# DeltaNet core: per-head-pair output norm and gate folded into the pair pipeline, with a new staging buffer and shared PSUM bank

A Trainium2 kernel in raw Bass, reviewed for correctness before it was run.

## The reference

~~~python
import math
import jax, jax.numpy as jnp
from jax import lax
import numpy as np
D_MODEL = 1024
BATCH = 1
SEQ = 128
DEPTH = 4
DEC_BATCH = 1
DEC_SEQ = 128
PAST_LEN = 128
GRID_W = 64
N_MIXERS = 3
N_DN = (DEPTH + 2) // 3
N_SC = (DEPTH + 1) // 3
N_NA = DEPTH // 3
N_DENSE = (DEPTH + 1) // 2
N_MOE = DEPTH // 2
DN_DK = 128
DN_DV = 128
DN_HEADS = D_MODEL // DN_DK
DN_CONV = 3
DN_CHUNK = 64
SC_CONV = 3
NA_HD = 64
NA_HEADS = D_MODEL // NA_HD
WIN_H = 8
WIN_W = 16
NA_QB = WIN_W
NA_KB = 2 * WIN_W
D_FF = 2816
N_EXPERTS = 8
TOP_K = 2
D_FF_EXPERT = 1408
EPS = 1e-6
NEG_INF = -1e30
kernel_name = "hybrid_diffusion_trunk_step"
def rms_norm(x, g):
    x32 = x.astype(jnp.float32)
    y = x32 * lax.rsqrt(jnp.mean(x32 * x32, axis=-1, keepdims=True) + EPS)
    return (y * g.astype(jnp.float32)).astype(x.dtype)
def l2_norm(x):
    x32 = x.astype(jnp.float32)
    return x32 * lax.rsqrt(jnp.sum(x32 * x32, axis=-1, keepdims=True) + EPS)
def modulate(x, g, shift, scale):
    return rms_norm(x, g) * (1 + scale) + shift
def conv_centred(x, w):
    k = w.shape[0]
    t = x.shape[1]
    p = k // 2
    xp = jnp.pad(x, ((0, 0), (p, p), (0, 0)))
    return sum(xp[:, j:j + t] * w[j] for j in range(k))
def chunk_gated_delta(q, k, v, g, beta, s0):
    b, h, t, dk = q.shape
    dv = v.shape[-1]
    c = DN_CHUNK
    n = t // c
    q = q.reshape(b, h, n, c, dk)
    k = k.reshape(b, h, n, c, dk)
    v = v.reshape(b, h, n, c, dv)
    g = jnp.cumsum(g.reshape(b, h, n, c), axis=-1)
    beta = beta.reshape(b, h, n, c)
    incl = jnp.tril(jnp.ones((c, c), dtype=bool))
    strict = jnp.tril(jnp.ones((c, c), dtype=bool), -1)
    diff = g[..., :, None] - g[..., None, :]
    decay = jnp.where(incl, jnp.exp(jnp.where(incl, diff, 0.0)), 0.0)
    kb = k * beta[..., None]
    a = jnp.where(strict, jnp.einsum('bhnid,bhnjd->bhnij', kb, k) * decay, 0.0)
    lower = a + jnp.eye(c, dtype=a.dtype)
    rhs = jnp.concatenate([v * beta[..., None], kb * jnp.exp(g)[..., None]], axis=-1)
    sol = lax.linalg.triangular_solve(lower, rhs, left_side=True, lower=True, unit_diagonal=True)
    u, w = sol[..., :dv], sol[..., dv:]
    qk = jnp.einsum('bhnid,bhnjd->bhnij', q, k) * decay
    def step(s, xs):
        q_c, k_c, u_c, w_c, g_c, qk_c = xs
        v_new = u_c - jnp.einsum('bhck,bhkv->bhcv', w_c, s)
        o_c = (jnp.einsum('bhck,bhkv->bhcv', q_c * jnp.exp(g_c)[..., None], s)
               + jnp.einsum('bhij,bhjv->bhiv', qk_c, v_new))
        g_last = g_c[..., -1:]
        s = (s * jnp.exp(g_last)[..., None]
             + jnp.einsum('bhck,bhcv->bhkv', k_c * jnp.exp(g_last - g_c)[..., None], v_new))
        return s, o_c
    xs = tuple(jnp.moveaxis(z, 2, 0) for z in (q, k, u, w, g, qk))
    s_final, o = lax.scan(step, s0, xs)
    o = jnp.moveaxis(o, 0, 2).reshape(b, h, t, dv)
    return o, s_final
def deltanet_mixer(h, s0, w_in, w_ab, conv_w, a_log, dt_bias, norm_g, w_out):
    b, t, _ = h.shape
    proj = h @ w_in
    qkv = jax.nn.silu(conv_centred(proj[..., :3 * D_MODEL], conv_w))
    z = proj[..., 3 * D_MODEL:]
    q, k, v = jnp.split(qkv, 3, axis=-1)
    def heads(x, d):
        return x.reshape(b, t, DN_HEADS, d).transpose(0, 2, 1, 3).astype(jnp.float32)
    q = l2_norm(heads(q, DN_DK)) * (DN_DK ** -0.5)
    k = l2_norm(heads(k, DN_DK))
    v = heads(v, DN_DV)
    ab = (h @ w_ab).astype(jnp.float32).reshape(b, t, 2, 2, DN_HEADS)
    g = -jnp.exp(a_log.astype(jnp.float32)) * jax.nn.softplus(ab[:, :, :, 0] + dt_bias.astype(jnp.float32))
    beta = jax.nn.sigmoid(ab[:, :, :, 1])
    g = g.transpose(0, 2, 3, 1)
    beta = beta.transpose(0, 2, 3, 1)
    s0 = s0.astype(jnp.float32)
    o_f, s_f = chunk_gated_delta(q, k, v, g[:, 0], beta[:, 0], s0[:, 0])
    def flip(x):
        return jnp.flip(x, axis=2)
    o_b, s_b = chunk_gated_delta(flip(q), flip(k), flip(v), flip(g[:, 1]), flip(beta[:, 1]), s0[:, 1])
    o = (o_f + flip(o_b)).transpose(0, 2, 1, 3)
    o = rms_norm(o, norm_g) * jax.nn.silu(z.reshape(b, t, DN_HEADS, DN_DV).astype(jnp.float32))
    out = o.reshape(b, t, D_MODEL).astype(h.dtype) @ w_out
    return out, jnp.stack([s_f, s_b], axis=1)
def shortconv_mixer(h, w_in, conv_w, w_out):
    bg, cg, u = jnp.split(h @ w_in, 3, axis=-1)
    return (bg * conv_centred(cg * u, conv_w)) @ w_out
def na_project(h, w_qkv, q_norm, k_norm):
    b, t, _ = h.shape
    q, k, v = jnp.split(h @ w_qkv, 3, axis=-1)
    def heads(x):
        return x.reshape(b, t, NA_HEADS, NA_HD).transpose(0, 2, 1, 3)
    return rms_norm(heads(q), q_norm), rms_norm(heads(k), k_norm), heads(v)
def merge_heads(o):
    b, h, t, d = o.shape
    return o.transpose(0, 2, 1, 3).reshape(b, t, h * d)
def na_context(h, w_qkv, q_norm, k_norm, w_out):
    q, k, v = na_project(h, w_qkv, q_norm, k_norm)
    s = jnp.einsum('bhqd,bhkd->bhqk', q, k).astype(jnp.float32) * (NA_HD ** -0.5)
    p = jax.nn.softmax(s, axis=-1).astype(v.dtype)
    o = jnp.einsum('bhqk,bhkd->bhqd', p, v)
    return merge_heads(o).astype(h.dtype) @ w_out, k, v
def na_latent(h, k_ctx, v_ctx, w_qkv, q_norm, k_norm, rpb, w_out):
    b, n, _ = h.shape
    rows = n // GRID_W
    kh = min(WIN_H, rows)
    ncb = GRID_W // NA_QB
    q, k, v = na_project(h, w_qkv, q_norm, k_norm)
    r = jnp.arange(rows)
    key_rows = jnp.clip(r - kh // 2, 0, rows - kh)[:, None] + jnp.arange(kh)
    c0 = jnp.arange(ncb) * NA_QB
    key_cols = jnp.clip(c0 - WIN_W // 2, 0, GRID_W - NA_KB)[:, None] + jnp.arange(NA_KB)
    q_cols = c0[:, None] + jnp.arange(NA_QB)
    col_start = jnp.clip(q_cols - WIN_W // 2, 0, GRID_W - WIN_W)[..., None]
    col_ok = (key_cols[:, None, :] >= col_start) & (key_cols[:, None, :] < col_start + WIN_W)
    mask = jnp.broadcast_to(col_ok[:, :, None, :], (ncb, NA_QB, kh, NA_KB)).reshape(ncb, NA_QB, kh * NA_KB)
    idx = (key_rows[:, None, :, None] * GRID_W + key_cols[None, :, None, :]).reshape(rows, ncb, kh * NA_KB)
    k_blk = jnp.take(k, idx, axis=2)
    v_blk = jnp.take(v, idx, axis=2)
    q_blk = q.reshape(b, NA_HEADS, rows, ncb, NA_QB, NA_HD)
    dr = key_rows - r[:, None] + (WIN_H - 1)
    dc = jnp.clip(key_cols[:, None, :] - q_cols[:, :, None] + (WIN_W - 1), 0, 2 * WIN_W - 2)
    bias = rpb[:, dr[:, None, None, :, None], dc[None, :, :, None, :]]
    bias = bias.reshape(NA_HEADS, rows, ncb, NA_QB, kh * NA_KB).astype(jnp.float32)
    scale = NA_HD ** -0.5
    s_loc = jnp.einsum('bhrcqd,bhrckd->bhrcqk', q_blk, k_blk).astype(jnp.float32) * scale + bias
    s_loc = jnp.where(mask, s_loc, NEG_INF)
    s_ctx = jnp.einsum('bhrcqd,bhld->bhrcql', q_blk, k_ctx).astype(jnp.float32) * scale
    p = jax.nn.softmax(jnp.concatenate([s_loc, s_ctx], axis=-1), axis=-1)
    nloc = kh * NA_KB
    o = (jnp.einsum('bhrcqk,bhrckd->bhrcqd', p[..., :nloc].astype(v.dtype), v_blk)
         + jnp.einsum('bhrcql,bhld->bhrcqd', p[..., nloc:].astype(v_ctx.dtype), v_ctx))
    o = o.reshape(b, NA_HEADS, n, NA_HD)
    return merge_heads(o).astype(h.dtype) @ w_out
def dense_ffn(h, w_gu, w_down):
    g, u = jnp.split(h @ w_gu, 2, axis=-1)
    return (jax.nn.silu(g) * u) @ w_down
def moe_ffn(h, router, w_gu, w_down):
    logits = (h @ router).astype(jnp.float32)
    top_v, top_i = lax.top_k(logits, TOP_K)
    w = jax.nn.softmax(top_v, axis=-1)
    combine = jnp.sum(jax.nn.one_hot(top_i, N_EXPERTS, dtype=jnp.float32) * w[..., None], axis=-2)
    gu = jnp.einsum('btd,edf->btef', h, w_gu)
    g, u = jnp.split(gu, 2, axis=-1)
    act = jax.nn.silu(g) * u * combine[..., None].astype(h.dtype)
    return jnp.einsum('btef,efd->btd', act, w_down)
def setup_inputs(seed: int = 0) -> dict:
    key = jax.random.key(seed)
    ks = iter(jax.random.split(key, 48))
    f32 = jnp.float32
    D = D_MODEL
    def nrm(shape, s):
        return jax.random.normal(next(ks), shape, f32) * s
    def gain(shape):
        return 1.0 + nrm(shape, 0.05)
    x_prompt = nrm((BATCH, SEQ, D), 1.0)
    x_sample = nrm((DEC_BATCH, DEC_SEQ, D), 1.0)
    state_dn = nrm((DEC_BATCH, N_DN, 2, DN_HEADS, DN_DK, DN_DV), 0.1)
    cache_na_k = nrm((DEC_BATCH, N_NA, NA_HEADS, PAST_LEN, NA_HD), 1.0)
    cache_na_v = nrm((DEC_BATCH, N_NA, NA_HEADS, PAST_LEN, NA_HD), 1.0)
    c = nrm((DEC_BATCH, D), 1.0)
    c_ctx = nrm((D,), 1.0)
    ada_w = nrm((DEPTH, D, 6 * D), D ** -0.5)
    ada_b = nrm((DEPTH, 6 * D), 0.02)
    norm_mix = gain((DEPTH, D))
    norm_ffn = gain((DEPTH, D))
    dn_w_in = nrm((N_DN, D, 4 * D), D ** -0.5)
    dn_w_ab = nrm((N_DN, D, 4 * DN_HEADS), D ** -0.5)
    dn_conv = nrm((N_DN, DN_CONV, 3 * D), DN_CONV ** -0.5)
    dn_a_log = jnp.log(jax.random.uniform(next(ks), (N_DN, 2, DN_HEADS), f32, 1.0, 16.0))
    dt = jnp.exp(jax.random.uniform(next(ks), (N_DN, 2, DN_HEADS), f32, math.log(1e-3), math.log(1e-1)))
    dn_dt_bias = dt + jnp.log(-jnp.expm1(-dt))
    dn_norm = gain((N_DN, DN_DV))
    dn_w_out = nrm((N_DN, D, D), D ** -0.5)
    sc_w_in = nrm((N_SC, D, 3 * D), D ** -0.5)
    sc_conv = nrm((N_SC, SC_CONV, D), SC_CONV ** -0.5)
    sc_w_out = nrm((N_SC, D, D), D ** -0.5)
    na_w_qkv = nrm((N_NA, D, 3 * D), D ** -0.5)
    na_q_norm = gain((N_NA, NA_HD))
    na_k_norm = gain((N_NA, NA_HD))
    na_rpb = nrm((N_NA, NA_HEADS, 2 * WIN_H - 1, 2 * WIN_W - 1), 0.1)
    na_w_out = nrm((N_NA, D, D), D ** -0.5)
    ff_w_gu = nrm((N_DENSE, D, 2 * D_FF), D ** -0.5)
    ff_w_down = nrm((N_DENSE, D_FF, D), D_FF ** -0.5)
    moe_router = nrm((N_MOE, D, N_EXPERTS), D ** -0.5)
    moe_w_gu = nrm((N_MOE, N_EXPERTS, D, 2 * D_FF_EXPERT), D ** -0.5)
    moe_w_down = nrm((N_MOE, N_EXPERTS, D_FF_EXPERT, D), D_FF_EXPERT ** -0.5)
    return {
        "x_prompt": x_prompt, "x_sample": x_sample,
        "state_dn": state_dn, "cache_na_k": cache_na_k, "cache_na_v": cache_na_v,
        "c": c, "c_ctx": c_ctx,
        "ada_w": ada_w, "ada_b": ada_b, "norm_mix": norm_mix, "norm_ffn": norm_ffn,
        "dn_w_in": dn_w_in, "dn_w_ab": dn_w_ab, "dn_conv": dn_conv, "dn_a_log": dn_a_log,
        "dn_dt_bias": dn_dt_bias, "dn_norm": dn_norm, "dn_w_out": dn_w_out,
        "sc_w_in": sc_w_in, "sc_conv": sc_conv, "sc_w_out": sc_w_out,
        "na_w_qkv": na_w_qkv, "na_q_norm": na_q_norm, "na_k_norm": na_k_norm,
        "na_rpb": na_rpb, "na_w_out": na_w_out,
        "ff_w_gu": ff_w_gu, "ff_w_down": ff_w_down,
        "moe_router": moe_router, "moe_w_gu": moe_w_gu, "moe_w_down": moe_w_down,
    }
def reference(x_prompt, x_sample, state_dn, cache_na_k, cache_na_v, c, c_ctx,
              ada_w, ada_b, norm_mix, norm_ffn,
              dn_w_in, dn_w_ab, dn_conv, dn_a_log, dn_dt_bias, dn_norm, dn_w_out,
              sc_w_in, sc_conv, sc_w_out,
              na_w_qkv, na_q_norm, na_k_norm, na_rpb, na_w_out,
              ff_w_gu, ff_w_down, moe_router, moe_w_gu, moe_w_down):
    xp = x_prompt
    xs = x_sample
    new_dn, new_k, new_v = [], [], []
    for i in range(DEPTH):
        m_ctx = jnp.split(jax.nn.silu(c_ctx) @ ada_w[i] + ada_b[i], 6, axis=-1)
        m_lat = [z[:, None, :] for z in jnp.split(jax.nn.silu(c) @ ada_w[i] + ada_b[i], 6, axis=-1)]
        hp = modulate(xp, norm_mix[i], m_ctx[0], m_ctx[1])
        hs = modulate(xs, norm_mix[i], m_lat[0], m_lat[1])
        kind = i % N_MIXERS
        j = i // N_MIXERS
        if kind == 0:
            wts = (dn_w_in[j], dn_w_ab[j], dn_conv[j], dn_a_log[j], dn_dt_bias[j], dn_norm[j], dn_w_out[j])
            s_zero = jnp.zeros((xp.shape[0], 2, DN_HEADS, DN_DK, DN_DV), jnp.float32)
            yp, st = deltanet_mixer(hp, s_zero, *wts)
            ys, _ = deltanet_mixer(hs, state_dn[:, j], *wts)
            new_dn.append(st)
        elif kind == 1:
            yp = shortconv_mixer(hp, sc_w_in[j], sc_conv[j], sc_w_out[j])
            ys = shortconv_mixer(hs, sc_w_in[j], sc_conv[j], sc_w_out[j])
        else:
            yp, kc, vc = na_context(hp, na_w_qkv[j], na_q_norm[j], na_k_norm[j], na_w_out[j])
            ys = na_latent(hs, cache_na_k[:, j], cache_na_v[:, j], na_w_qkv[j], na_q_norm[j],
                           na_k_norm[j], na_rpb[j], na_w_out[j])
            new_k.append(kc)
            new_v.append(vc)
        xp = xp + m_ctx[2] * yp
        xs = xs + m_lat[2] * ys
        hp = modulate(xp, norm_ffn[i], m_ctx[3], m_ctx[4])
        hs = modulate(xs, norm_ffn[i], m_lat[3], m_lat[4])
        f = i // 2
        if i % 2 == 0:
            fp = dense_ffn(hp, ff_w_gu[f], ff_w_down[f])
            fs = dense_ffn(hs, ff_w_gu[f], ff_w_down[f])
        else:
            fp = moe_ffn(hp, moe_router[f], moe_w_gu[f], moe_w_down[f])
            fs = moe_ffn(hs, moe_router[f], moe_w_gu[f], moe_w_down[f])
        xp = xp + m_ctx[5] * fp
        xs = xs + m_lat[5] * fs
    return (xp, xs, jnp.stack(new_dn, axis=1), jnp.stack(new_k, axis=1), jnp.stack(new_v, axis=1))
_drawn_inputs = setup_inputs
def setup_inputs(seed=0):
    import zlib
    import numpy as np
    out = dict(_drawn_inputs(seed))
    spreads = {}
    factors = {'na_q_norm': 7.883, 'na_rpb': 8.0}
    for name, (base, spread) in spreads.items():
        noise = np.random.default_rng([zlib.crc32(name.encode()), seed]).standard_normal(out[name].shape)
        drawn = base * np.exp(spread * noise) if base else spread * noise
        out[name] = __import__('jax').numpy.asarray(drawn.astype(out[name].dtype))
    for name, factor in factors.items():
        out[name] = (out[name] * factor).astype(out[name].dtype)
    return out
~~~

## The kernel before

This version passed the check below.

Parts that the change does not touch are left out, as marked.

~~~python
from contextlib import ExitStack
import numpy as np
import concourse.bass as bass
from concourse import mybir
ALU = mybir.AluOpType
ACT = mybir.ActivationFunctionType
AX = mybir.AxisListType
F32 = mybir.dt.float32
P = 128
DM = 1024
KC = DM // P
T = 128
NT = 2 * T
DEPTH = 4
H = 8
NH = 16
HD = 64
DFF, DFE, NE, TOP_K = 2816, 1408, 8, 2
N_PAR = 12 + 8 + 3 + 4
GRID_W, WIN_H, WIN_W = 64, 8, 16
EPS = 1e-6
NEG = -1e30
SLOTS = 11
SLOT = 3072
SCR = {"dn": 5, "na": 3}
LEV = 6
HB = 64
CAP, SMALL_CAP, BLK, GW, DW = 96, 64, 32, 384, 256
STEPS, QUARTER = 3, 256
EXTRA = 5
NARROW = NE - 1
ROUND_CAP = [CAP, SMALL_CAP, CAP, SMALL_CAP, CAP, SMALL_CAP, CAP] + [P] * (1 + EXTRA + 1)
COLS = NE + EXTRA + 1
RND = NE + EXTRA
assert len(ROUND_CAP) == COLS
CAND = 3 * NE
KIND = ["dn", "sc", "na", "dn"]
C_ID, C_ONE, C_TF, C_TB, C_BLK, C_NAM, C_IDC, C_LEV = 0, 128, 256, 384, 512, 640, 768, 832
C_RK = C_LEV + LEV * 2 * HB
C_CAP = C_RK + NE * NE
C_RCAP = C_CAP + 2 * P
NCONST = C_RCAP + COLS
# ... lines 43 to 68 left out
N_IN = {"dn": 16, "sc": 12, "na": 12}
ADA_K, ADA_T = KC, 3
ADA_N = ADA_K * ADA_T
EARLY, GATES, CORE, NA_IN, NA_GATES = 8, 16, 48, 8, 16
# ... lines 73 to 131 left out
PLAN = Plan()
DN_LAYERS = [l for l in range(DEPTH) if KIND[l] == "dn"]
def trunk(nc, a, outs):
    y_p, y_s, new_dn, new_k, new_v = outs
    with ExitStack() as ctx:
        def sb(name, shape):
            return ctx.enter_context(nc.sbuf_tensor(name, shape, F32))
        def sem(name):
            return ctx.enter_context(nc.semaphore(name))
# ... lines 141 to 155 left out
        ps = ctx.enter_context(nc.psum_tensor("ps", [P, 8, 512], F32))
        y_rows = nc.dram_tensor("y_rows", (RND * P, DM), F32, kind="Internal").ap()
        rpad = nc.dram_tensor("rpb_rows", (NH * 3, GRID_W * 127), F32, kind="Internal").ap()
# ... lines 159 to 257 left out
        PAIRS, ZB = H // 2, 1
        PANELS = [{1: 5, 8: 1, 9: 1, 10: 1, 12: 1, 13: 1, 14: 1, 15: 1}]
# ... lines 260 to 268 left out
        NA_ACC = 7
        NA_PANELS = [2, 2, 2, 2, 0, 3, 3, 2, 0, 0]
        NA_DONE, NA_TURN = (3, 7), (4, 8)
        assert sum(NA_PANELS) == NA_GATES
        SMALL = {0: 48, 1: 64, 3: 112}
        FFN0 = {0: 0, 2: 22}
        FB = [0, 1, 7]
        GU_FREE = {0: 1, 1: 2, 4: 3, 5: 4, 2: 5, 3: 6, 6: 5, 7: 6}
        DN_FREE = {8: 2, 9: 3, 10: 4}
        GATE, UP, GATE_D, UP_D = [0, 4, 6], [1, 5, 7], 2, 3
        PG, PU = [0, 2, 0], [1, 3, 1]
        D_PARTS = {1: [(0, 0, 0, 256), (1, 256, 0, 128)], 2: [(1, 0, 128, 128), (2, 128, 0, 256)]}
        D_AT = {(9, 0): (1, 0), (10, 0): (1, 1), (9, 1): (1, 2), (10, 1): (2, 0), (9, 2): (2, 1), (10, 2): (2, 2)}
        ROWS = [64, 64, 64, 64, 73, 24, 2, 73]
# ... lines 283 to 301 left out
        def AT(l, p): return scratch(l, 2560 * p, 4, P)
        def QD(l, p): return scratch(l, 2560 * p + 512, 4, P)
        def TT(l, p): return scratch(l, 2560 * p + 1024, 4, P)
        def UT(l, p): return scratch(l, 2560 * p + 1536, 2, 4, HB)
        def MM(l, p): return scratch(l, 2560 * p + 2048, 4, P)
        def MW(l, p): return scratch(l, 2560 * p + 2048, 4, HB)
        def S0(l): return scratch(l, 10240, 2, H, P)
        def STG(l, p): return scratch(l, 12288 + 256 * p, 2, P)
        def QE(l, p): return scratch(l, 12800 + 256 * p, 2, P)
        def R0(l, p): return scratch(l, 13824 + 256 * p, 2, P)
        def VS(l, p): return scratch(l, 14848 + 256 * p, 2, P)
        def ROWS512(l, core=False):
            if KIND[l] == "na" and not core:
                return scratch(l, 4096, 512)
            return hT[:, 4:6, :].rearrange("p k n -> p (k n)") if core else scratch(l, 4608, 512)
        def CB(l, b): return scratch(l, 520 * b, 2, 2, 130)
        def CY(l, b): return scratch(l, 1040 + 512 * b, 2, NT)
        def SQ(l, b): return scratch(l, (7168 if KIND[l] == "na" else 2560) + 512 * b, 512)
        def RS(l, b): return scratch(l, (8192 if KIND[l] == "na" else 3584) + 512 * b, 512)
        def SS(p): return scratch(2, 4096 + 768 * p, 2, 384)
        def PT(p): return scratch(2, 5632 + 768 * p, 2, 384)
        kctok, vctx, kctxT = scratch(2, 0, NH * HD), scratch(2, 1024, NH, HD), scratch(2, 2048, KC, P)
        ktok_na = scratch(2, 3072, NH * HD)
        def pair(t, w):
            return t[:, 2 * w:2 * w + 2, :].rearrange("p c n -> p (c n)")
        block = ctx.enter_context(nc.Block())
        @block.sync
        def _(sp):
            sp.dma_start(cst[:, 0:C_TF], a["consts"][:, 0:C_TF]).then_inc(consts_in, 16)
            sp.dma_start(xtok[:, 0, :], a["x_prompt"][0]).then_inc(x_in, 16)
            sp.dma_start(xtok[:, 1, :], a["x_sample"][0]).then_inc(x_in, 16)
# ... lines 333 to 337 left out
            def free(kind, m):
# ... lines 339 to 350 left out
                else:
                    sp.wait_ge(d_mix, 4 if m == 0 else 12)
                    for out in state_out:
                        sp.wait_ge(out, 64 if m == 0 else 128)
# ... lines 355 to 448 left out
        def _(po):
# ... lines 450 to 470 left out
            def dn_states(l):
# ... lines 472 to 477 left out
                for h in range(H):
                    po.wait_ge(a_o, H * i + h + 1)
                    po.dma_start(new_dn[0, j, :, h].rearrange("d k v -> k d v"), STG(l, h % 2)) \
                        .then_inc(state_out[h % 2], 16)
# ... lines 482 to 539 left out
        def _(pe):
# ... lines 541 to 555 left out
            ada_next, ada_turned = [0], [0]
            def ada_turn(tr, buf):
                t = ada_turned[0]
                ada_turned[0] += 1
# ... lines 560 to 599 left out
            def out_proj(l):
                def mixed(k):
                    if KIND[l] == "na":
                        pe.wait_ge(a_mix, k + 1)
                    elif k % 2 == 0:
                        pe.wait_ge(d_mix, MIX0[l] + k // 2 + 1)
                pe.wait_ge(d_ar, ada_turned[0])
                for i in range(4):
                    if i >= 2:
                        pe.wait_ge(d_x, 8 * l + i - 1)
                    project(PLAN.first[l]["out"][i], i % 2, mixT, mixed=mixed if i == 0 else None)
            def sums(l, w, src_bank, mat):
                pe.wait_ge(a_l2sq, L20[l] + w + 1)
                if w >= 2:
                    pe.wait_ge(a_l2n, L20[l] + w - 1)
                mm(ps[:, src_bank, :], mat, SQ(l, w % 2)).then_inc(p_l2, 1)
            def deltanet(l):
                i = DN_LAYERS.index(l)
                pe.wait_ge(consts_in, 32)
                u = PLAN.first[l]["in"]
                def gates_in():
                    pe.wait_ge(small_in, SMALL[l])
                    for g in range(2):
                        for k in range(KC):
                            mm(ps[:, 6, 32 * g:32 * g + 32], hT[:, k, g * P:(g + 1) * P], wab[:, k, :],
                               k == 0, k == KC - 1)
                    mm(ps[:, 6, 64:96], ones[0:1, :], arow[0:1, :]).then_inc(p_ab, 1)
                def v_turned(m):
                    pe.wait_ge(a_sl, SL0[l] + 12)
# ... lines 629 to 634 left out
                def gates_sums():
                    pe.wait_ge(d_gate, 3 * i + 2)
                    if l == 0:
                        pe.wait_ge(d_ar, ada_turned[0])
                    for d in range(2):
                        mm(ps[:, 6, 16 * d:16 * d + 16], tri[d], sv(G_, 32)[:, 16 * d:16 * d + 16])
                    mm(ps[:, 6, 32:64], ones, sv(G_, 32)).then_inc(p_ab, 1)
                def k_turned(m):
                    pe.wait_ge(d_vt, VT0[l] + 4)
                    pe.wait_ge(d_l2, L20[l] + 6 + 2 * m)
                    for c in range(4):
                        ins = pe.transpose(ps[:, 4 + m, c * P:(c + 1) * P], kT[:, 4 * m + c, 0:P], ident)
# ... lines 647 to 676 left out
                k_turned(1)
                pe.wait_ge(d_ar, ada_turned[0])
                pe.wait_ge(s0_in, 32 * (i + 1))
                pe.wait_ge(d_kt, KT0[l] + 2)
# ... lines 681 to 686 left out
                def s_gc(h, w, hd, X, Y):
                    if h < 2:
                        pe.wait_ge(d_gate, 3 * i + 3)
                    if h >= 4:
                        pe.wait_ge(a_o, hd - 3)
                    for c, d, g in combos():
                        k = (2 * d + g) * H + h
                        ins = pe.transpose(cols(X, c), sv(GC, 32)[:, k:k + 1].to_broadcast([P, P]), ident)
                    ins.then_inc(p_gc, 1)
                def s_kk(h, w, hd, X, Y):
                    if h >= 2:
                        pe.wait_ge(a_ut, nth(hd - 2, LEV - 1, LEV))
                    for g in range(2):
                        q, kk = qT[:, h, g * P:(g + 1) * P], kT[:, h, g * P:(g + 1) * P]
                        mm(cols(Y, g), kk, kk)
                        ins = mm(cols(Y, 2 + g), kk, q)
                    ins.then_inc(p_kk, 1)
                def s_ks(j):
                    if j == 0 or l == 0:
                        pe.wait_ge(d_ar, ada_turned[0])
                    for h in (2 * j, 2 * j + 1):
                        for d in range(2):
                            ins = mm(cols(ZB, 2 * (h % 2) + d), kT[:, h, P:NT], S0(l)[:, d, h, :])
                    ins.then_inc(p_ks, 1)
                def blocks():
                    for c in range(4):
                        for b in range(2):
                            yield c, slice(HB * b, HB * b + HB)
                def utps(Y, half, c, r):
                    x = HB * (4 * half + c)
                    return ps[r, Y, x:x + HB]
                def s_t(h, w, hd, X, Y):
                    pe.wait_ge(d_qd, hd + 1)
                    pe.wait_ge(a_qe, hd + 1)
                    t = UT(l, w)[:, 1]
                    for c, r in blocks():
# ... lines 723 to 725 left out
                    ins.then_inc(p_ut, 1)
                def s_w(lev):
                    def f(h, w, hd, X, Y):
                        pe.wait_ge(a_ut, nth(hd, lev - 1, LEV))
                        for c, r in blocks():
                            ins = mm(ps[r, X, HB * c:HB * c + HB], AT(l, w)[r, c, r], UT(l, w)[r, 0, c, :])
                        ins.then_inc(p_w, 1)
                    return f
                def s_ut(lev):
                    def f(h, w, hd, X, Y):
                        pe.wait_ge(d_m, nth(hd, lev - 1, LEV - 1))
                        last = lev == LEV - 1
                        if not last:
                            for c, r in blocks():
# ... lines 740 to 746 left out
                def s_y(h, w, hd, X, Y):
                    pe.wait_ge(a_ut, nth(hd, LEV - 1, LEV))
                    pe.wait_ge(d_r0, hd + 1)
                    for c, r in blocks():
                        v = vtok[:, h, 0, :] if c % 2 == 0 else R0(l, w)[:, c // 2, :]
                        ins = mm(ps[r, X, c * P:(c + 1) * P], UT(l, w)[r, 1, c, :], v[r, :], c == 0, False,
                                 skip_group_check=True)
                    ins.then_inc(p_y, 1)
                lo, hi = slice(0, HB), slice(HB, P)
                half = [(0, lo, hi), (2, hi, lo), (1, lo, hi), (3, hi, lo)]
                def s_z(j):
                    last = head(l, j, 1)[2] + 1
                    pe.wait_ge(d_r0, last + (2 if j + 1 < PAIRS else 0))
                    if l == 0:
                        pe.wait_ge(d_ar, ada_turned[0])
                    pe.wait_ge(a_y, last)
                    for p in range(2):
                        w = head(l, j, p)[1]
                        for c, src, dst in half:
                            ins = mm(ps[dst, ZB, (2 * p + c % 2) * P:(2 * p + c % 2 + 1) * P], AT(l, w)[src, c, dst],
                                     MM(l, w)[src, c, :])
                    ins.then_inc(p_z, 1)
                def s_tz(h, w, hd, X, Y):
                    pe.wait_ge(a_z, hd + 1)
                    for c, src, dst in half:
                        ins = mm(ps[dst, X, c * P:(c + 1) * P], UT(l, w)[dst, 1, c, :], TT(l, w)[dst, c, :], False,
                                 True, skip_group_check=True)
                    ins.then_inc(p_tz, 1)
                def s_o(h, w, hd, X, Y):
                    pe.wait_ge(d_v, hd + 1)
                    for g in range(2):
                        terms = [(MM(l, w)[:, 2 * d + g, :], QD(l, w)[:, 2 * d + g, :]) for d in range(2)]
                        if g == 1:
                            terms += [(S0(l)[:, d, h, :], QE(l, w)[:, d, :]) for d in range(2)]
                        for t, (x, y) in enumerate(terms):
                            mm(cols(X, g), x, y, t == 0, t == len(terms) - 1)
                    for d in range(2):
                        ins = mm(cols(X, 2 + d), ktok[:, h, :], VS(l, h % 2)[:, d, :])
                    ins.then_inc(p_o, 1)
                def panels(j, x):
                    for _ in range(PANELS[j].get(x, 0) if l == 0 and j < PAIRS else 0):
                        ada(0)
                def turn(j, when):
                    if l == 0 and j in when:
                        pe.wait_ge(d_r0, head(l, j, 1)[2] + 1)
                        ada_turn(ZB, ROWS512(l, True))
                def both(step, j):
                    for p in range(2):
                        step(*head(l, j, p))
                both(s_gc, 0)
                for j in range(PAIRS + 1):
                    new, old = j < PAIRS, j > 0
                    if new:
                        both(s_kk, j)
                        s_ks(j)
                        panels(j, 1)
                    if old:
                        both(s_y, j - 1)
                        s_z(j - 1)
                    if new:
                        s_t(*head(l, j, 0))
                    if old:
                        panels(j, 3)
                        both(s_tz, j - 1)
                        panels(j, 4)
                    if new:
                        s_t(*head(l, j, 1))
                    if old:
                        both(s_o, j - 1)
                        panels(j, 5)
                    for lev in range(1, LEV if new else 1):
                        both(s_w(lev), j)
                        panels(j, 5 + 2 * lev)
                        both(s_ut(lev), j)
                        if lev in (1, 3):
                            turn(j, TURN_UT1 if lev == 1 else TURN_UT3)
                        panels(j, 6 + 2 * lev)
                        if lev == LEV - 2 and j + 1 < PAIRS:
                            both(s_gc, j + 1)
                if l == 0:
                    ada_turn(ZB, ROWS512(l, True))
                for m in range(4):
                    sums(l, 8 + m, 2 + m % 2, ones)
            def shortconv(l):
                u = PLAN.first[l]["in"]
                for n in range(12):
                    j, part = n // 3, n % 3
                    if n >= 2:
                        m = n - 2
                        if m % 3 == 2:
                            pe.wait_ge(d_prod, m // 3 + 1)
                        else:
                            pe.wait_ge(a_pj, PJ0[l] + 2 * (m // 3) + m % 3 + 1)
                    project(u[n], n % 2, hT, 2 * l if n == 0 else None)
                pe.wait_ge(a_pj, PJ0[l] + 8)
            def attention(l):
                u = PLAN.first[l]["in"]
                for w in range(12):
                    if w >= 2:
                        pe.wait_ge(a_pj, PJ0[l] + w - 1)
                    project(u[w], w % 2, hT, 2 * l if w == 0 else None)
                    if 1 <= w <= NA_IN:
                        ada(2, 3, ROWS512(l))
                ada_turn(3, ROWS512(l))
                pe.wait_ge(ctx_in, 32)
                for m in range(2):
# ... lines 853 to 857 left out
                for m in range(4):
# ... lines 859 to 864 left out
                    ins.then_inc(p_vt, 1)
                pe.wait_ge(d_ar, ada_turned[0])
                for w in range(8):
                    sums(l, w, 2 + w % 2, blk64)
                pe.wait_ge(d_vt, VT0[l] + 4)
                pe.wait_ge(d_l2, L20[l] + 8)
                for m in range(2):
                    for c in range(4):
# ... lines 873 to 875 left out
                pe.wait_ge(d_kt, KT0[l] + 2)
                pe.wait_ge(d_ar, ada_turned[0])
                def scores(j):
                    if j >= 2:
# ... lines 880 to 910 left out
                for x in range(KC + 2):
# ... lines 912 to 917 left out
                    if x in NA_TURN:
                        ada_turn(NA_ACC, ROWS512(l, True))
                        pe.wait_ge(d_ar, ada_turned[0])
                    if x >= 2:
                        values(x - 2)
            done = [0]
            def experts(l):
# ... lines 925 to 941 left out
                mm(ps[:, 3, 0:16], tri[0], sv(SEL, 16), True, False, skip_group_check=True)
                mm(ps[:, 3, 8:16], ones, sel[:, 0, :], False, True, skip_group_check=True).then_inc(moe["p_rt"], 1)
                mm(ps[:, 0, 0:8], ones, sel[:, 0, :], True, False)
                mm(ps[:, 0, 0:8], ones, sel[:, 1, :], False, True).then_inc(moe["p_rt"], 1)
                def gather(half):
                    for c in range(4):
# ... lines 948 to 1253 left out
        def _(act):
# ... lines 1255 to 1265 left out
            def norm(s):
                act.preload_act_table_set("natural_log_exp_and_others")
                for b in range(4):
# ... lines 1269 to 1272 left out
                    else:
                        act.wait_ge(d_pro, 4)
                    f(hT[:, 2 * b:2 * b + 2, :], xT[:, 2 * b:2 * b + 2, :], ACT.Square).then_inc(a_sq, 1)
                act.wait_ge(p_ss, s + 1)
                link(f(rstd[:], ps[:, 7, 0:NT], ACT.Ln, scale=1.0 / DM, bias=eps[:, 0:1]))
                f(rstd[:], rstd[:], ACT.Exp, scale=-0.5).then_inc(a_rs, 1)
                l, m = s // 2, s % 2
                for k in range(KC):
                    act.wait_ge(d_nx, 4 * s + k // 2 + 1)
                    f(hT[:, k, P:NT], mixT[:, k, P:NT], ACT.Identity, scale=gscs[:, l, m, k, 1:2],
                      bias=mods[:, l, 24 * m + k, 1:2]).then_inc(a_h, 1)
            def groups(l, srcs, w0, scale, ready):
                n = len(srcs)
                def square(w):
                    ready(w)
                    if w >= 2:
                        act.wait_ge(p_l2, L20[l] + w0 + w - 1)
                    f(SQ(l, (w0 + w) % 2), srcs[w], ACT.Square).then_inc(a_l2sq, 1)
                act.preload_act_table_set("natural_log_exp_and_others")
                square(0)
                for w in range(n):
                    if w + 1 < n:
                        square(w + 1)
                    v = w0 + w
                    act.wait_ge(p_l2, L20[l] + v + 1)
                    if v >= 2:
                        act.wait_ge(d_l2, L20[l] + v - 1)
                    f(RS(l, v % 2), ps[:, 2 + v % 2, :], ACT.Ln, scale=scale, bias=eps[:, 0:1]).then_inc(a_l2n, 1)
                    act.wait_ge(a_l2n, L20[l] + v + 1)
                    f(RS(l, v % 2), RS(l, v % 2), ACT.Exp, scale=-0.5).then_inc(a_l2r, 1)
            def deltanet(l):
                i = DN_LAYERS.index(l)
# ... lines 1305 to 1323 left out
                link(f(sv(EX, 32), sv(AU, 32), ACT.Exp, scale=-1.0))
                f(sv(LN1, 32), sv(EX, 32), ACT.Ln, bias=ones[:, 0:1]).then_inc(a_gate, 1)
                groups(l, [pair(qT, w) for w in range(4)] + [pair(kT, w) for w in range(4)], 0, 1.0,
                       lambda w: act.wait_ge(a_sl, SL0[l] + 12) if w == 0 else None)
                act.wait_ge(d_gate, 3 * i + 3)
                f(sv(EG, 32), sv(GC, 32), ACT.Exp)
                f(sv(KD, 32), sv(TG, 32), ACT.Exp).then_inc(a_gate, 1)
                for m in range(4):
                    act.wait_ge(d_z, 4 * i + m + 1)
# ... lines 1333 to 1336 left out
                def s_qe(h, w, hd, X, Y):
                    act.wait_ge(d_dec, hd + 1)
                    f(flat(TT(l, w)), flat(TT(l, w)), ACT.Exp).then_inc(a_dec, 1)
                    f(QE(l, w), ps4(X)[:, 1:4:2, :], ACT.Exp).then_inc(a_qe, 1)
                def s_ut(lev):
                    def g(h, w, hd, X, Y):
                        act.wait_ge(p_ut, nth(hd, lev, LEV))
                        first = 256 if lev == LEV - 1 else 0
                        last = 256 if lev == 0 else 512
                        f(UT(l, w).rearrange("p u c n -> p (u c n)")[:, first:last], ps[:, Y, first:last],
                          ACT.Copy).then_inc(a_ut, 1)
                    return g
                def s_y(h, w, hd, X, Y):
                    act.wait_ge(p_y, hd + 1)
                    f(flat(MM(l, w)), ps[:, X, :], ACT.Copy).then_inc(a_y, 1)
                def s_z(h, w, hd, X, Y):
                    p = h % 2
                    act.wait_ge(p_z, hd // 2 + 1)
                    f(TT(l, w)[HB:P, 0:2, :], ps4(ZB)[HB:P, 2 * p:2 * p + 2, :], ACT.Copy, scale=-1.0)
                    f(TT(l, w)[0:HB, 2:4, :], ps4(ZB)[0:HB, 2 * p:2 * p + 2, :], ACT.Copy, scale=-1.0) \
                        .then_inc(a_z, 1)
                def s_o(h, w, hd, X, Y):
                    act.wait_ge(p_o, hd + 1)
                    if hd >= 2:
                        act.wait_ge(state_out[h % 2], 16 * (hd // 2))
                    f(mixT[:, h, :], ps[:, X, 0:NT], ACT.Copy)
                    f(flat(STG(l, h % 2)), ps[:, X, NT:2 * NT], ACT.Copy).then_inc(a_o, 1)
                def both(step, j):
                    for p in range(2):
                        step(*head(l, j, p))
                both(s_qe, 0)
                for j in range(PAIRS + 1):
                    if j > 0:
                        both(s_y, j - 1)
                        both(s_z, j - 1)
                    if j < PAIRS:
                        both(s_ut(0), j)
                    if j > 0:
                        both(s_o, j - 1)
                    for lev in range(1, LEV if j < PAIRS else 1):
                        if lev == LEV - 1 and j + 1 < PAIRS:
                            both(s_qe, j + 1)
                        both(s_ut(lev), j)
                groups(l, [pair(mixT, m) for m in range(4)], 8, 1.0 / P,
                       lambda w: act.wait_ge(a_o, H * (i + 1)) if w == 0 else None)
            def shortconv(l):
                u = PLAN.first[l]["in"]
                for j in range(4):
                    if j >= 2:
                        act.wait_ge(d_mix, MIX0[l] + j - 1)
                    for part, t in ((0, sc_b), (1, sc_c)):
                        act.wait_ge(unit_done, u[3 * j + part] + 1)
                        f(t[:, j % 2].rearrange("p c n -> p (c n)"), ps[:, (3 * j + part) % 2, :],
                          ACT.Copy).then_inc(a_pj, 1)
            def attention(l):
                u = PLAN.first[l]["in"]
                dest = [pair(t, w) for t in (qT, kT, mixT) for w in range(4)]
                for w in range(12):
                    act.wait_ge(unit_done, u[w] + 1)
                    f(dest[w], ps[:, w % 2, :], ACT.Copy).then_inc(a_pj, 1)
                groups(l, [pair(qT, w) for w in range(4)] + [pair(kT, w) for w in range(4)], 0, 1.0 / HD,
                       lambda w: act.wait_ge(a_pj, PJ0[l] + 12) if w == 0 else None)
                def expo(j):
                    p = j % 2
# ... lines 1401 to 1403 left out
                    for hh in range(2):
                        for m, (x, y) in enumerate(((0, 2 * P), (2 * P, 3 * P))):
                            ins = f(SS(p)[:, hh, x:y], ps[:, 2 * p + hh, x:y], ACT.Exp,
                                    bias=sv(MX4, 32)[:, 8 * p + 2 * m + hh:8 * p + 2 * m + hh + 1],
                                    accum_out=sv(MX4, 32)[:, 8 * p + 4 + 2 * m + hh:8 * p + 5 + 2 * m + hh])
                    ins.then_inc(a_exp, 1)
# ... lines 1410 to 1412 left out
                def mixed(j):
                    act.wait_ge(p_av, j + 1)
                    f(mixT[:, j, :], ps[:, 6, 0:NT], ACT.Copy).then_inc(a_mix, 1)
                for x in range(KC + 2):
                    if x >= 2:
# ... lines 1418 to 1423 left out
            def experts(l):
                i, q0 = l // 2, done[0]
                act.wait_ge(moe["d_lg"], i + 1)
                f(sv(CMB, 16), sv(CMB, 16), ACT.Exp).then_inc(moe["a_lg"], 1)
                for m in range(0, 4, 2):
                    act.wait_ge(moe["p_ht"], 4 * i + m + 1)
# ... lines 1430 to 1570 left out
        def _(dve):
# ... lines 1572 to 1580 left out
            for b in range(4):
                dve.wait_ge(p_pro, b + 1)
                cp(pair(xT, b), ps[:, 2 + b, :]).then_inc(d_pro, 1)
            dve.wait_ge(p_pro, 5)
            cp(sv(LG, 16), ps[:, 1, 0:16]).then_inc(d_pro, 1)
# ... lines 1586 to 1593 left out
            def ada_rows(acc, buf):
# ... lines 1595 to 1597 left out
                cp(buf, ps[:, acc, :]).then_inc(d_ae, 1)
            def modulation(tr):
                i = ada_in[0]
                ada_in[0] += 1
# ... lines 1602 to 1605 left out
                got = ps[:, tr, :].rearrange("p (s q r) -> p s q r", s=4, q=4)[:, :, :, 0:2]
                tt(new, got, bias.to_broadcast([P, 4, 4, 2]), ALU.add).then_inc(d_ar, 1)
                if t != 1:
                    m = t // 2
                    dve.wait_ge(d_ar, i + 1)
                    link(stt(gscs[:, l, m], mods[:, l, 24 * m + 8:24 * m + 16, :], 1.0,
                             par[:, l, 48 + 8 * m:56 + 8 * m, None].to_broadcast([P, KC, 2]), ALU.add, ALU.mult))
# ... lines 1613 to 1650 left out
            def deltanet(l):
# ... lines 1652 to 1685 left out
                def z_out(m):
                    dve.wait_ge(unit_done, PLAN.first[l]["in"][12 + m] + 1)
                    cp(pair(zT, m), ps[:, m % 2, :]).then_inc(d_z, 1)
                def l2(*ws):
                    for w in ws:
                        t = pair(qT if w < 4 else kT, w % 4)
                        dve.wait_ge(a_l2r, L20[l] + w + 1)
                        stt(t, t, float(P) ** -0.5 if w < 4 else 1.0, RS(l, w % 2), ALU.mult, ALU.mult) \
                            .then_inc(d_l2, 1)
                z_out(0)
                v_turned(0)
# ... lines 1697 to 1746 left out
                def s_qd(h, w, hd, X, Y):
                    dve.wait_ge(a_dec, hd + 1)
                    dve.wait_ge(p_kk, hd + 1)
                    for d in range(2):
                        for g in range(2):
                            c = 2 * d + g
                            ins = stt(AT(l, w)[:, c, :], ps4(Y)[:, g, :], col(BETA, d, g, h), TT(l, w)[:, c, :],
                                      ALU.mult, ALU.mult)
                    link(ins)
# ... lines 1756 to 1759 left out
                    tt(UT(l, w)[:, 1], MW(l, w), identc[:, None, :].to_broadcast([P, 4, HB]), ALU.add)
                    tt(four(QD(l, w)), ps4(Y)[:, None, 2:4, :].to_broadcast([P, 2, 2, P]), four(TT(l, w)),
                       ALU.mult).then_inc(d_qd, 1)
                    dve.wait_ge(a_qe, hd + 1)
                    tt(QE(l, w), QE(l, w), qT[:, h, None, P:NT].to_broadcast([P, 2, P]), ALU.mult)
                def s_m(lev):
                    def f(h, w, hd, X, Y):
                        dve.wait_ge(p_w, nth(hd, lev - 1, LEV - 1))
                        tt(four(MW(l, w)), ps[:, X, 0:4 * HB].rearrange("p (d g n) -> p d g n", d=2, g=2), level(lev),
                           ALU.mult).then_inc(d_m, 1)
                    return f
                def s_v(h, w, hd, X, Y):
                    dve.wait_ge(p_tz, hd + 1)
                    tt(VS(l, h % 2), ps4(X)[:, 0:4:2, :], every(BKD, 2, h), ALU.mult)
                    tt(MM(l, w), ps4(X), every(BETA, 4, h), ALU.mult).then_inc(d_v, 1)
                def both(step, j):
                    for p in range(2):
                        step(*head(l, j, p))
                def out(j, when):
                    if l == 0 and j in when:
                        ada_rows(0, ROWS512(l, True))
                def turned(j, when):
                    if l == 0 and j in when:
                        modulation(ZB)
                both(s_dec, 0)
                for j in range(PAIRS + 1):
                    if j < PAIRS:
                        s_qd(*head(l, j, 0))
                        both(s_r0, j)
                        s_qd(*head(l, j, 1))
                    if j > 0:
                        both(s_v, j - 1)
                    out(j, OUT_QD)
                    for lev in range(1, LEV if j < PAIRS else 1):
                        if lev == 2:
                            turned(j, TURN_UT1)
                        if lev == 4:
                            turned(j, TURN_UT3)
                        if lev == LEV - 1 and j + 1 < PAIRS:
                            both(s_dec, j + 1)
                        both(s_m(lev), j)
                        if lev == 3:
                            out(j, OUT_M3)
                        if lev == LEV - 1:
                            out(j, OUT_M5)
                if l == 0:
                    modulation(ZB)
                for m in range(4):
                    dve.wait_ge(a_l2r, L20[l] + 8 + m + 1)
                    t = pair(mixT, m)
                    ins = stt(t, t, par[:, 4 + l, 72:73], RS(l, m % 2), ALU.mult, ALU.mult)
                    ins.then_inc(d_l2, 1)
                    dve.wait_ge(d_l2, L20[l] + 8 + m + 1)
                    tt(t, t, pair(zT, m), ALU.mult).then_inc(d_mix, 1)
            def shortconv(l):
                u = PLAN.first[l]["in"]
                for b in range(2):
                    dve.memset(sc_cu[:, b, :, :, 0:1], 0.0)
                    ins = dve.memset(sc_cu[:, b, :, :, 129:130], 0.0)
                link(ins)
                for j in range(4):
                    b = j % 2
                    dve.wait_ge(a_pj, PJ0[l] + 2 * j + 2)
                    dve.wait_ge(unit_done, u[3 * j + 2] + 1)
                    tt(sc_cu[:, b].rearrange("p c g n -> p (c g) n")[:, :, 1:129],
                       sc_c[:, b].rearrange("p c (g n) -> p (c g) n", g=2), ps4((3 * j + 2) % 2),
                       ALU.mult).then_inc(d_prod, 1)
                    dve.wait_ge(d_prod, j + 1)
                    link(conv([sc_y[:, b, c, :] for c in range(2)], [sc_cu[:, b, c] for c in range(2)],
                               [lambda tap, n=2 * j + c: par[:, 5, 8 * tap + n:8 * tap + n + 1]
                                for c in range(2)]))
                    tt(mixT[:, 2 * j:2 * j + 2, :], sc_y[:, b], sc_b[:, b], ALU.mult).then_inc(d_mix, 1)
            def attention(l):
                dve.wait_ge(bias_in, 64)
                link(tt(na_bias, na_bias, cst[:, None, C_NAM:C_NAM + P].to_broadcast([P, NH, P]), ALU.add))
                ada_rows(2, ROWS512(l))
                modulation(3)
                for m in range(2):
                    dve.wait_ge(p_ct, m + 1)
# ... lines 1839 to 1843 left out
                for w in range(8):
                    t = pair(qT if w < 4 else kT, w % 4)
                    dve.wait_ge(a_l2r, L20[l] + w + 1)
                    stt(t, t, sv(GQ, 2)[:, 1:2] if w < 4 else par[:, 6, 1:2], RS(l, w % 2),
                        ALU.mult, ALU.mult).then_inc(d_l2, 1)
                for m in range(2):
                    dve.wait_ge(p_kt, KT0[l] + m + 1)
# ... lines 1851 to 2135 left out
_INS = ["x_prompt", "x_sample", "state_dn", "cache_na_k", "cache_na_v", "c", "c_ctx", "ada_w", "ada_b",
# ... lines 2137 to 2139 left out
_OUTS = [(1, T, DM), (1, T, DM), (1, 2, 2, H, P, P), (1, 1, NH, T, HD), (1, 1, NH, T, HD)]
def kernel(**inputs):
# ... lines 2142 to 2145 left out
    for name in _INS + ["consts"]:
        x = shape_constants() if name == "consts" else np.ascontiguousarray(inputs[name])
        arrays[f"in_{name}"] = x
        args[name] = nc.dram_tensor(f"in_{name}", x.shape, mybir.dt.from_np(x.dtype), kind="ExternalInput").ap()
    outs = [nc.dram_tensor(f"out_{i}", shape, F32, kind="ExternalOutput").ap() for i, shape in enumerate(_OUTS)]
# ... lines 2151 to 2154 left out
~~~

## The change

The DeltaNet output norm and the z gate used to run as a serial tail once all four head pairs were done. This version runs them one pair behind the core. ACT squares a pair after `s_o`, PE sums it with `ones` into bank `ZB` at level 2, ACT forms the reciprocal root at level 3, and DVE applies gain and gate after level 4. A 512-column view of `hT` called `ON()` holds the squares and then the root, and the last modulation transpose moves to bank 7, so only the fourth pair's norm is left after the loop.

~~~diff
--- before.py
+++ after.py
@@ -313,8 +313,9 @@
         def ROWS512(l, core=False):
             if KIND[l] == "na" and not core:
                 return scratch(l, 4096, 512)
             return hT[:, 4:6, :].rearrange("p k n -> p (k n)") if core else scratch(l, 4608, 512)
+        def ON(): return hT[:, 6:8, :].rearrange("p k n -> p (k n)")
         def CB(l, b): return scratch(l, 520 * b, 2, 2, 130)
         def CY(l, b): return scratch(l, 1040 + 512 * b, 2, NT)
         def SQ(l, b): return scratch(l, (7168 if KIND[l] == "na" else 2560) + 512 * b, 512)
         def RS(l, b): return scratch(l, (8192 if KIND[l] == "na" else 3584) + 512 * b, 512)
@@ -703,8 +704,10 @@
                     ins.then_inc(p_kk, 1)
                 def s_ks(j):
                     if j == 0 or l == 0:
                         pe.wait_ge(d_ar, ada_turned[0])
+                    if j >= 2:
+                        pe.wait_ge(a_l2n, L20[l] + 8 + j - 1)
                     for h in (2 * j, 2 * j + 1):
                         for d in range(2):
                             ins = mm(cols(ZB, 2 * (h % 2) + d), kT[:, h, P:NT], S0(l)[:, d, h, :])
                     ins.then_inc(p_ks, 1)
@@ -759,8 +762,10 @@
                     pe.wait_ge(d_r0, last + (2 if j + 1 < PAIRS else 0))
                     if l == 0:
                         pe.wait_ge(d_ar, ada_turned[0])
                     pe.wait_ge(a_y, last)
+                    if j == PAIRS - 1:
+                        pe.wait_ge(a_l2n, L20[l] + 8 + j)
                     for p in range(2):
                         w = head(l, j, p)[1]
                         for c, src, dst in half:
                             ins = mm(ps[dst, ZB, (2 * p + c % 2) * P:(2 * p + c % 2 + 1) * P], AT(l, w)[src, c, dst],
@@ -782,14 +787,21 @@
                             mm(cols(X, g), x, y, t == 0, t == len(terms) - 1)
                     for d in range(2):
                         ins = mm(cols(X, 2 + d), ktok[:, h, :], VS(l, h % 2)[:, d, :])
                     ins.then_inc(p_o, 1)
+                def s_norm(m):
+                    pe.wait_ge(a_l2sq, L20[l] + 8 + m + 1)
+                    if l == 0:
+                        pe.wait_ge(d_ar, ada_turned[0])
+                    mm(ps[:, ZB, :], ones, ON()).then_inc(p_l2, 1)
                 def panels(j, x):
                     for _ in range(PANELS[j].get(x, 0) if l == 0 and j < PAIRS else 0):
                         ada(0)
                 def turn(j, when):
                     if l == 0 and j in when:
                         pe.wait_ge(d_r0, head(l, j, 1)[2] + 1)
+                        if j > 0:
+                            pe.wait_ge(a_l2n, L20[l] + 8 + j - (0 if when == TURN_UT3 else 1))
                         ada_turn(ZB, ROWS512(l, True))
                 def both(step, j):
                     for p in range(2):
                         step(*head(l, j, p))
@@ -817,17 +829,18 @@
                     for lev in range(1, LEV if new else 1):
                         both(s_w(lev), j)
                         panels(j, 5 + 2 * lev)
                         both(s_ut(lev), j)
+                        if lev == 2 and old:
+                            s_norm(j - 1)
                         if lev in (1, 3):
                             turn(j, TURN_UT1 if lev == 1 else TURN_UT3)
                         panels(j, 6 + 2 * lev)
                         if lev == LEV - 2 and j + 1 < PAIRS:
                             both(s_gc, j + 1)
+                s_norm(PAIRS - 1)
                 if l == 0:
-                    ada_turn(ZB, ROWS512(l, True))
-                for m in range(4):
-                    sums(l, 8 + m, 2 + m % 2, ones)
+                    ada_turn(7, ROWS512(l, True))
             def shortconv(l):
                 u = PLAN.first[l]["in"]
                 for n in range(12):
                     j, part = n // 3, n % 3
@@ -1360,8 +1373,18 @@
                     if hd >= 2:
                         act.wait_ge(state_out[h % 2], 16 * (hd // 2))
                     f(mixT[:, h, :], ps[:, X, 0:NT], ACT.Copy)
                     f(flat(STG(l, h % 2)), ps[:, X, NT:2 * NT], ACT.Copy).then_inc(a_o, 1)
+                def s_square(m):
+                    act.wait_ge(a_o, H * i + 2 * m + 2)
+                    if m >= 1:
+                        act.wait_ge(d_l2, L20[l] + 8 + m)
+                    f(ON(), pair(mixT, m), ACT.Square).then_inc(a_l2sq, 1)
+                def s_root(m):
+                    act.wait_ge(p_l2, L20[l] + 8 + m + 1)
+                    f(ON(), ps[:, ZB, :], ACT.Ln, scale=1.0 / P, bias=eps[:, 0:1]).then_inc(a_l2n, 1)
+                    act.wait_ge(a_l2n, L20[l] + 8 + m + 1)
+                    f(ON(), ON(), ACT.Exp, scale=-0.5).then_inc(a_l2r, 1)
                 def both(step, j):
                     for p in range(2):
                         step(*head(l, j, p))
                 both(s_qe, 0)
@@ -1372,14 +1395,17 @@
                     if j < PAIRS:
                         both(s_ut(0), j)
                     if j > 0:
                         both(s_o, j - 1)
+                    if j > 0:
+                        s_square(j - 1)
                     for lev in range(1, LEV if j < PAIRS else 1):
                         if lev == LEV - 1 and j + 1 < PAIRS:
                             both(s_qe, j + 1)
                         both(s_ut(lev), j)
-                groups(l, [pair(mixT, m) for m in range(4)], 8, 1.0 / P,
-                       lambda w: act.wait_ge(a_o, H * (i + 1)) if w == 0 else None)
+                        if lev == 3 and j > 0:
+                            s_root(j - 1)
+                s_root(PAIRS - 1)
             def shortconv(l):
                 u = PLAN.first[l]["in"]
                 for j in range(4):
                     if j >= 2:
@@ -1771,8 +1797,16 @@
                 def s_v(h, w, hd, X, Y):
                     dve.wait_ge(p_tz, hd + 1)
                     tt(VS(l, h % 2), ps4(X)[:, 0:4:2, :], every(BKD, 2, h), ALU.mult)
                     tt(MM(l, w), ps4(X), every(BETA, 4, h), ALU.mult).then_inc(d_v, 1)
+                def s_gain(m):
+                    dve.wait_ge(a_l2r, L20[l] + 8 + m + 1)
+                    t = pair(mixT, m)
+                    stt(t, t, par[:, 4 + l, 72:73], ON(), ALU.mult, ALU.mult).then_inc(d_l2, 1)
+                def s_gate(m):
+                    t = pair(mixT, m)
+                    dve.wait_ge(d_l2, L20[l] + 8 + m + 1)
+                    tt(t, t, pair(zT, m), ALU.mult).then_inc(d_mix, 1)
                 def both(step, j):
                     for p in range(2):
                         step(*head(l, j, p))
                 def out(j, when):
@@ -1797,21 +1831,19 @@
                             turned(j, TURN_UT3)
                         if lev == LEV - 1 and j + 1 < PAIRS:
                             both(s_dec, j + 1)
                         both(s_m(lev), j)
+                        if lev == LEV - 2 and j > 0:
+                            s_gain(j - 1)
+                            s_gate(j - 1)
                         if lev == 3:
                             out(j, OUT_M3)
                         if lev == LEV - 1:
                             out(j, OUT_M5)
+                s_gain(PAIRS - 1)
+                s_gate(PAIRS - 1)
                 if l == 0:
-                    modulation(ZB)
-                for m in range(4):
-                    dve.wait_ge(a_l2r, L20[l] + 8 + m + 1)
-                    t = pair(mixT, m)
-                    ins = stt(t, t, par[:, 4 + l, 72:73], RS(l, m % 2), ALU.mult, ALU.mult)
-                    ins.then_inc(d_l2, 1)
-                    dve.wait_ge(d_l2, L20[l] + 8 + m + 1)
-                    tt(t, t, pair(zT, m), ALU.mult).then_inc(d_mix, 1)
+                    modulation(7)
             def shortconv(l):
                 u = PLAN.first[l]["in"]
                 for b in range(2):
                     dve.memset(sc_cu[:, b, :, :, 0:1], 0.0)
~~~

## The check

The check is the build for the chip, then a run in the instruction-level simulator with its race detector on. The run must end, and the outputs must be finite and agree with the reference within bounds. The ways it can end:

A. it passes
B. a data race: two accesses to the same memory (SBUF, PSUM or DRAM) that nothing orders, a PSUM bank conflict among them
C. a semaphore race: a wait that different increments can meet, or an increment or clear that is not ordered with a wait and can change what the wait sees
D. deadlock or hang: instructions wait on each other for ever, whether the build finds the cycle, the simulator stops, or the run times out
E. NaN or inf turns up in an output or on the way
F. wrong values: finite, but they differ from the reference by more than the check allows
G. a read of memory that was never written or still holds another tile's data, or an access out of bounds
H. the build refuses the kernel: no space, an operand or instruction that the hardware rules do not allow, or a check of the builder such as low-precision accumulation
I. the chip stops the program with an error

## The review, before the run

**Bank `ZB` (1), the riskiest place.** It now has four writers on PE: `s_ks`, `s_z`, `s_norm` and `turn`. Trip j runs `s_ks(j)`, `s_z(j-1)`, an optional level-1 turn, `s_norm(j-1)`, then an optional level-3 turn.
- `s_norm(j-1)` after `s_z(j-1)`: ACT's read is closed because `s_tz` waits `a_z` for both heads. DVE's read of `s_ks(j)` is closed because `s_z` waits `d_r0` at `last + 2`.
- `s_norm` after a level-1 turn: `pe.wait_ge(d_ar, ada_turned[0])`. DVE runs that modulation at the start of level 2, before the `s_m(2)` that PE's `s_ut(2)` already needs, so there is no cycle.
- `s_ks(j)` after `s_norm(j-2)`: the wait is `L20+8+j-1`, exactly the count `s_root(j-2)` leaves. At j=1 no norm has run yet.
- `s_z(3)` has no `s_ks(4)` before it, hence the new wait `L20+8+3`, which `s_root(2)` supplies.
- Level-3 turn in trip j waits `L20+8+j`, which is `s_root(j-1)`. ACT reaches it after `s_ut(3)`, which PE has already issued.
- Level-1 turn waits one less. If `TURN_UT1 == TURN_UT3` held, the level-1 turn would wait for a root whose sum comes later on PE, and it would hang. The core has 48 panels, eight per turn, so six turns with one after the loop. That leaves five inside it, and two equal lists cannot share an odd total.
- Out-projection into bank 1 waits `d_mix`, which follows `a_l2r` of pair 3.

**`ON()` = `hT[:, 6:8, :]`.**
- First write is `s_square(0)`. The projections that read `hT` are finished, since ACT has waited on all four `d_z`.
- PE reads it after `a_l2sq`. ACT overwrites it only after `p_l2`. The in-place Exp waits `a_l2n`.
- DVE reads after `a_l2r`. The next square waits `d_l2 >= L20+8+m`, the count `s_gain(m-1)` leaves.
- `ROWS512(l, True)` is `hT[:, 4:6]`, so it is disjoint. The next `norm` writes `hT` only behind the residual update, later on DVE.
- The hidden allocation lines could place another DeltaNet buffer on chunks 6–7. The choice of 4:6 for the rows fits something in 0:4 and nothing above. This deserves the least trust.

**Counts.** `p_l2`, `a_l2sq`, `a_l2n`, `a_l2r` and `d_l2` still gain 8+4 per DeltaNet layer, and `d_mix` still gains 4. The `L20` and `MIX0` bases stay right. The slot release at `d_mix` 4 or 12 still falls on the last gate, after every compute user of the scratch.

**`mixT` and `zT`.** `s_square` waits `a_o >= H*i+2m+2`. `s_gain` follows through `a_l2sq`, `p_l2` and `a_l2r`. `s_gate` waits `d_l2` for its own read after write. The z activation precedes the core in ACT order. Later `s_o` writes go to other chunks.

**Bank 7 for the last turn.** It is one of the head banks. `s_norm(3)` before it waits `a_l2sq`, which follows `a_o` for all eight heads. DVE's read in `s_v` is behind `d_v`. DVE's `modulation(7)` matches, and `out_proj` waits `d_ar` before anything else. Attention already turns through bank 7.

**Deadlock.** ACT's `s_square(j-1)` needs `s_gain(j-2)` from DVE's previous trip. DVE's `s_gain(j-1)` after `s_m(4)` needs ACT level 3, which needs PE level 2. Every edge points backward. The dependence on state stores already existed through `s_gc` waiting `a_o`.

**Shapes, tables and numerics.** `ON()`, `pair(mixT, m)` and `ps[:, ZB, :]` are all [128, 512]. The formula, `1/P` scale, eps and gain column are unchanged. The dropped `preload_act_table_set` should cost only table loads: the Trainium skill's "ScalarE: Activation LUTs" page says the load is normally placed before any activation that needs one.

Chances: A 86, B 5, C 1, D 3, E 0.5, F 3, G 0.5, H 0.9, I 0.1.

Forecast: A

## The result

The version passed the check. It also gave the right result on a Trainium2 chip.

## Which parts matter

Each of these was run through the same check:

- the change without its part at lines 1775 to 1813 (from `def both(step, j):`) of the kernel before: deadlocked ("DeadlockException: Deadlock detected! / simulate(): machine quiescent with 59 timeline(s) still parked — deadlock: /   core 0 I-1013: parked on SemWait { wait: SyncWait { sync_type: semaphore, id: 192, ant_name: Some("a_o"), wait_mode: sem_ge_imm, wait_value: Some(5), wait_reg: None }, receive_overhead_ns: 8 }")

## Why

**The ring through `ON()`.** One 512-column buffer carries the squares and then the root of all four pairs, so each pair must be drained before the next is squared.
- ACT holds back the next square with `act.wait_ge(d_l2, L20[l] + 8 + m)`. That is the count `s_gain(m-1)` leaves on DVE.
- PE's sum waits `pe.wait_ge(a_l2sq, L20[l] + 8 + m + 1)`. ACT overwrites the squares only after `act.wait_ge(p_l2, L20[l] + 8 + m + 1)`.
- DVE reads the root only after `dve.wait_ge(a_l2r, L20[l] + 8 + m + 1)`.

**What the run with the DVE part left out shows.** That run keeps the old DVE tail, so `d_l2` does not pass `L20[l] + 8` until DVE's pair loop is over.
- In code order on ACT, trip 1 does `s_o` for heads 0 and 1, then `s_square(0)`, which has no `d_l2` wait. Trip 2 does `s_o` for heads 2 and 3, which brings `a_o` to 4 in layer 0. Next comes `s_square(1)`, which waits `d_l2` for `L20+9`, and only after it the level-1 `s_ut`.
- The holder of that increment is DVE's tail, after its loop. DVE is still in trip 2: its level-2 `s_m` needs `p_w`, PE's level-2 `s_w` needs `a_ut` of level 1, and that `s_ut` stands behind the waiting `s_square(1)`. The ring is closed.
- The printed wait is `a_o` at 5. Among the printed lines it fits Pool's `po.wait_ge(a_o, H * i + h + 1)`, where 5 requires i = 0 and h = 4. Pool is then a bystander waiting for the fifth head, which agrees with `a_o` stopping at 4.

So with this one buffer the gain must run inside DVE's loop, ahead of every DVE step that depends on ACT work behind the next square. The passing version places `s_gain(j-1)` after the level-4 `s_m` of trip j, one trip ahead of `s_square(j)`.

**Bank `ZB`.** It is shared by `s_ks`, `s_z`, `s_norm` and `turn`.
- For the first three pairs, the sum of pair j-1 is written at level 2 of trip j and read by ACT's Ln after its level-3 `s_ut`; the fourth pair's sum and Ln come after the loop.
- The tightest follower is a level-3 turn in the same trip. Its other printed wait, `d_r0`, says nothing of that Ln; the waits inside `ada_turn` are in omitted lines. The wait `L20[l] + 8 + j` equals the count after `s_root(j-1)` and is the ordering edge. As far as the printed lines show, one less would let the transposes overwrite an unread sum (not run).
- One more on a level-1 turn in a trip j > 0 would hang, because that sum is issued later on PE (not run).
- `s_ks(j)` waits `L20+8+j-1`, left by `s_root(j-2)`. `s_z(3)` waits `L20+8+3`, left by `s_root(2)`. In both places PE also waits for a later ACT instruction (`a_ut` of level 5, `a_y`), so whether these two new waits are strictly needed is not run.
- After a turn, `s_norm` waits `d_ar`, so DVE has read the transposes first.

**Counts.** Each DeltaNet layer still adds 12 to `p_l2`, `a_l2sq`, `a_l2n`, `a_l2r` and `d_l2`, and 4 to `d_mix`. The `L20` and `MIX0` bases and the release at `d_mix` 4 or 12 therefore still fit.

**Last turn.** `ada_turn(7, ...)` on PE and `modulation(7)` on DVE changed together, and `out_proj` waits `d_ar` first. Changing only one side would read the wrong bank (the run without the DVE part has this mismatch, but it hung before reaching it).

**Not settled.** The contents of `TURN_UT1`, `TURN_UT3` and the other tenants of `hT` are in omitted lines. The pass shows no harm from them, not how much room is left.

## On a chip

A simulator pass leaves open whether the active table set holds Ln and Exp now that the core's later `preload_act_table_set` is gone. The Trainium skill's ScalarE page says a missing function writes wrong values without a fault. The reported correct result on a Trainium2 chip answers this for that run.

## The review in hindsight

The forecast was right. The step that decided it was the Deadlock paragraph: "ACT's `s_square(j-1)` needs `s_gain(j-2)` from DVE's previous trip", with every edge found to point backward. The run without the DVE part turns exactly that edge forward, and it hangs.

The parity argument for the turn lists was a reasonable way to close a suspicion about `when == TURN_UT3` when the lists themselves are left out, though it rests on eight panels per turn, which the printed lines do not show in full. The absence of a hang agrees with it.

The place named as least trusted, other tenants of `hT` chunks 6 and 7, proved harmless.

One small gap: for the waits in `s_ks` and `s_z` the review checked the counts but did not note that `a_ut` and `a_y` already put PE behind the same Ln in ACT's order.

## What to carry to other kernels

When a serial tail is folded into a pipelined loop with one shared buffer, move the consumer that frees the buffer into the loop together with the producer. If it stays after the loop, the producer's second trip waits for a step the loop cannot reach, as the run with the DVE part left out shows. For each wait, work out with numbers which trip's increment meets it, and check that neither this increment nor anything it depends on stands behind that wait in any engine's code order. In a deadlock report, the parked instruction that is printed may be a bystander, so use its wait value to find where the real waiter stopped.
